# A change to a kernel

A Trainium2 kernel in raw Bass. Each change is traced through the code before it is run; then its result is given, and at the end why.

## The inputs

From the reference program:

~~~python
D_MODEL = 1024
BATCH = 1
SEQ = 1024
DEPTH = 2
CTX_LEN = 256
GRID_W = 64
ROPE_BASE = 10000.0
Q_BLOCK = 128
RMS_EPS = 1e-6
LN_EPS = 1e-5
A_WIDTH = 512
A_KERNEL = 31
B_HEADS = 4
B_HEAD_DIM = 64
B_V_DIM = 2 * B_HEAD_DIM
B_QK_COLS = B_HEADS * 2 * B_HEAD_DIM
B_WIDTH = B_HEADS * B_V_DIM
AB_IN = 2 * A_WIDTH + 2 * B_QK_COLS + B_WIDTH
AB_OUT = A_WIDTH + B_WIDTH
C_HEADS = 16
C_NOPE = 64
C_ROPE = 32
C_V = 64
C_Q_RANK = 768
C_KV_RANK = 256
C_IN = C_Q_RANK + C_KV_RANK + C_ROPE
FFN_HIDDEN = 2816
FFN_KERNEL = 3
N_EVEN = (DEPTH + 1) // 2
N_ODD = DEPTH // 2
kernel_name = 'hybrid_conv_diffattn_mla_dit_trunk'
_drawn_inputs = setup_inputs
def setup_inputs(seed: int = 0) -> dict:
    key = jax.random.key(seed)
    ks = iter(jax.random.split(key, 40))
    def nrm(shape, scale):
        return jax.random.normal(next(ks), shape, jnp.float32) * scale
    def gain(shape):
        return 1.0 + nrm(shape, 0.05)
    D = D_MODEL
    F = FFN_HIDDEN
    return {
        'x': nrm((BATCH, SEQ, D), 1.0),
        'c': nrm((BATCH, D), 1.0),
        'ctx': nrm((BATCH, CTX_LEN, D), 1.0),
        'c_ctx': nrm((D,), 1.0),
        'ada_w': nrm((DEPTH, D, 6 * D), 0.5 * D ** -0.5),
        'ada_b': nrm((DEPTH, 6 * D), 0.02),
        'norm_mix_pre': gain((DEPTH, D)),
        'norm_mix_post': gain((DEPTH, D)),
        'norm_ffn_pre': gain((DEPTH, D)),
        'norm_ffn_post': gain((DEPTH, D)),
        'ffn_w_up': nrm((DEPTH, D, 2 * F), D ** -0.5),
        'ffn_conv_w': nrm((DEPTH, FFN_KERNEL, F), FFN_KERNEL ** -0.5),
        'ffn_conv_b': nrm((DEPTH, F), 0.02),
        'ffn_w_down': nrm((DEPTH, F, D), F ** -0.5),
        'ab_w_in': nrm((N_EVEN, D, AB_IN), D ** -0.5),
        'a_conv_w': nrm((N_EVEN, A_KERNEL, A_WIDTH), A_KERNEL ** -0.5),
        'a_conv_b': nrm((N_EVEN, A_WIDTH), 0.02),
        'a_ln_g': gain((N_EVEN, A_WIDTH)),
        'a_ln_b': nrm((N_EVEN, A_WIDTH), 0.02),
        'b_lambda': nrm((N_EVEN, 4, B_HEAD_DIM), 0.1),
        'b_subln': gain((N_EVEN, B_V_DIM)),
        'ab_w_out': nrm((N_EVEN, AB_OUT, D), AB_OUT ** -0.5),
        'c_w_in': nrm((N_ODD, D, C_IN), D ** -0.5),
        'c_q_norm': gain((N_ODD, C_Q_RANK)),
        'c_kv_norm': gain((N_ODD, C_KV_RANK)),
        'c_w_uq': nrm((N_ODD, C_Q_RANK, C_HEADS * (C_NOPE + C_ROPE)), C_Q_RANK ** -0.5),
        'c_w_ukv': nrm((N_ODD, C_KV_RANK, C_HEADS * (C_NOPE + C_V)), C_KV_RANK ** -0.5),
        'c_w_out': nrm((N_ODD, C_HEADS * C_V, D), (C_HEADS * C_V) ** -0.5),
    }
def setup_inputs(seed=0):
    import zlib
    import numpy as np
    out = dict(_drawn_inputs(seed))
    spreads = {}
    factors = {'norm_mix_pre': 3.671,
     'norm_ffn_post': 2.856,
     'ffn_conv_b': 7.992,
     'a_conv_b': 7.653,
     'a_ln_g': 5.226,
     'a_ln_b': 8.0,
     'b_lambda': 7.274,
     'b_subln': 3.791,
     'c_q_norm': 8.0,
     'c_kv_norm': 3.805}
    for name, (base, spread) in spreads.items():
        noise = np.random.default_rng([zlib.crc32(name.encode()), seed]).standard_normal(out[name].shape)
        drawn = base * np.exp(spread * noise) if base else spread * noise
        out[name] = jnp.asarray(drawn.astype(out[name].dtype))
    for name, factor in factors.items():
        out[name] = (out[name] * factor).astype(out[name].dtype)
    return out
~~~

## The kernel

This version passes the check below. Parts that the changes do not touch are left out, as marked.

~~~python
import math
from collections import namedtuple
from contextlib import ExitStack, contextmanager
import numpy as np
import concourse.bass as bass
from concourse import mybir
F32 = mybir.dt.float32
F32R = mybir.dt.float32r
ALU = mybir.AluOpType
ACT = mybir.ActivationFunctionType
AX = mybir.AxisListType
P = 128
BANK = 512
BLOCK = 32
D = 1024
KD = D // P
SEQ = 1024
CTX = 256
T = SEQ + CTX
XT = SEQ // P
TT = T // P
GRID_W = 64
ROPE_BASE = 10000.0
RMS_EPS = 1e-6
LN_EPS = 1e-5
A_WIDTH = 512
A_KERNEL = 31
B_HEADS = 4
# ... lines 29 to 39 left out
MIX_SHIFT, MIX_SCALE, MIX_GATE, FFN_SHIFT, FFN_SCALE, FFN_GATE = range(6)
# ... lines 41 to 43 left out
    def __init__(self, sem, ahead=0, step=1):
        self.sem, self.ahead, self.step = sem, ahead, step
# ... lines 46 to 48 left out
def stage(nc, name, signals, ahead=(), inherited=()):
# ... lines 50 to 59 left out
def exact_product(pe, out, a_hi, a_lo, b_hi, b_lo, first, last):
    pe.matmul(out, a_hi, b_hi, start=first, stop=False)
    pe.matmul(out, a_hi, b_lo, start=False, stop=False)
    return pe.matmul(out, a_lo, b_hi, start=False, stop=last)
def row(ap_1d, n=P):
    return ap_1d.rearrange("(a n) -> a n", a=1).broadcast_to([n, ap_1d.shape[0]])
def column(ap_1d):
    return ap_1d.rearrange("(k p) -> p k", p=P)
class Modulation:
    SIGNALS = ["ada0_in", "ada1_in", "ada2_in", "bias0_in", "bias1_in", "bias_clear", "ada_read", "row_done",
               "row0_stored", "row1_stored"]
    TILES = 4
    def __init__(self, nc, ctx, name, s, silu, mod, ada_w, ada_b, first, groups, width, ks, ring, ps):
        def sb(label, shape):
            return ctx.enter_context(nc.sbuf_tensor(f"{name}_{label}", shape, F32))
# ... lines 75 to 79 left out
        self.bias = sb("ada_b", [P, 2, width])
        self.rows = sb("mod_rows", [P, 2, width])
        self.ps = ps
# ... lines 83 to 90 left out
        g, part = divmod(n, self.pieces)
# ... lines 92 to 94 left out
        src = self.ada_w[layer].rearrange("(k p) n -> p k n", p=P)
# ... lines 96 to 108 left out
        g, part = divmod(n, self.pieces)
# ... lines 110 to 139 left out
        ps = ctx.enter_context(nc.psum_tensor("mod_ps", [P, BANK], F32))
        s = ctx.enter_context(stage(nc, "mod", Modulation.SIGNALS + ["cond_in", "silu_clear", "silu_done"]))
        m = Modulation(nc, ctx, "mod", s, silu, mod, ada_w, ada_b, 0, groups, BANK, 2, 3, lambda g: ps[:, :])
        block = ctx.enter_context(nc.Block())
# ... lines 144 to 154 left out
        def _(act):
            act.wait_ge(s.cond_in.sem, 32)
            act.wait_ge(s.silu_clear.sem, 1)
            act.activation(silu[:, :, 0:2], cond[:, :, :].rearrange("p r k -> p k r"), ACT.Silu)\
               .then_inc(s.silu_done.sem, 1)
        @block.tensor
        def _(pe):
            pe.wait_ge(s.silu_done.sem, 1)
            for n in range(LOADS):
                m.product(pe, n)
        @block.vector
        def _(dve):
            m.clear(dve)
            dve.memset(silu[:, :, :], 0.0).then_inc(s.silu_clear.sem, 1)
            for g in range(groups):
                m.add(dve, g)
# ... lines 171 to 173 left out
        block = ctx.enter_context(nc.Block())
        @block.sync
        def _(sp):
            for j, m in enumerate((ident, turn_a, turn_c)):
                sp.dma_start(m[:, :], consts[:, j * P:(j + 1) * P]).then_inc(s.const_in.sem, 16)
            sp.wait_ge(s.const_in.sem, 48)
class TokenTail:
    SIGNALS = ["half_set", "rows_in", "gs_done", "x0_in", "x1_in", "x2_in", "square", "rstd_step", "rstd", "post_step", "x_new",
               "x0_stored", "x1_stored", "x2_stored", "pre_step", "h_done", "h_turned", "h_hi", "h_lo"]
    def __init__(self, nc, ctx, name, s, post, pre, kinds, turns, ident):
        def sb(label, shape, dt=F32):
            return ctx.enter_context(nc.sbuf_tensor(f"{name}_{label}", shape, dt))
        self.s, self.post, self.pre, self.kinds, self.ident = s, post, pre, kinds, ident
        self.turns = turns
        self.x_in = [s.x0_in, s.x1_in, s.x2_in]
        self.x_stored = [s.x0_stored, s.x1_stored, s.x2_stored]
        self.x = sb("x", [P, 3, D])
        self.junk = sb("junk", [P, D])
        self.small = sb("small", [P, 8, TT])
        self.minus_half = sb("minus_half", [P, 1])
# ... lines 194 to 205 left out
    def kind(self, tile):
        return 0 if tile < XT else 1
# ... lines 208 to 230 left out
    def store_x(self, sp, turn, dst):
        s = self.s
        sp.wait_ge(s.x_new.sem, turn + 1)
        sp.dma_start(dst, self.x[:, turn % 3, :]).then_inc(self.x_stored[turn % 3].sem, 16)
# ... lines 235 to 272 left out
    def split_vector(self, dve, turn, hi, lo):
        s = self.s
        for b in range(2):
            dve.wait_ge(s.h_hi.sem, 2 * turn + b + 1)
            dve.tensor_tensor(lo[:, 4 * b:4 * b + 4, :],
                              self.turned[:, b, :].rearrange("p (k n) -> p k n", n=P),
                              hi[:, 4 * b:4 * b + 4, :].bitcast(F32), ALU.subtract).then_inc(s.h_lo.sem, 1)
# ... lines 280 to 299 left out
    def split_scalar(self, act, turn, hi):
        s = self.s
        for b in range(2):
            act.wait_ge(s.h_turned.sem, 2 * turn + b + 1)
            act.activation(hi[:, 4 * b:4 * b + 4, :], self.turned[:, b, :].rearrange("p (k n) -> p k n", n=P),
                           ACT.Copy).then_inc(s.h_hi.sem, 1)
# ... lines 306 to 310 left out
        ss, ms, rstd = (self.small[:, at + j, turn:turn + 1] for j in range(3))
# ... lines 312 to 333 left out
        block = ctx.enter_context(nc.Block())
        @block.sync
        def _(sp):
            def load_x(t):
                if t < TT:
                    tail.load_x(sp, t, x[t * P:(t + 1) * P, :] if t < XT
                                else ctx_rows[(t - XT) * P:(t - XT + 1) * P, :])
            tail.load_rows(sp)
            for t in range(TT):
                load_x(t)
        @block.scalar
        def _(act):
            act.wait_ge(s.gs_done.sem, 2)
            for t in range(TT + 1):
                if t < TT:
                    tail.pre_scalar(act, t)
                if t >= 1:
                    tail.split_scalar(act, t - 1, h_hi[:, :, (t - 1) * P:t * P])
# ... lines 352 to 360 left out
        def _(pool):
            tail.prepare_gpsimd(pool)
            for t in range(TT):
                tail.pre_gpsimd(pool, t)
        @block.tensor
        def _(pe):
            for t in range(TT):
                tail.turn_tensor(pe, t)
def project_conv_diff(nc, h_hi, h_lo, conv_out, qk, v_rows, w_in, conv_w, conv_b, cos, sin, turn):
    chunks = token_chunks(T)
# ... lines 371 to 374 left out
    AT = A_WIDTH // P
# ... lines 376 to 381 left out
        def sb(label, shape, dt=F32):
            return ctx.enter_context(nc.sbuf_tensor(f"ab_{label}", shape, dt))
        raw = sb("raw", [P, 2, KD, P])
        w_hi = sb("w_hi", [P, 2, KD, P], F32R)
        w_lo = sb("w_lo", [P, 2, KD, P], F32R)
# ... lines 387 to 395 left out
        part = sb("part", [P, SEQ])
# ... lines 397 to 407 left out
        block = ctx.enter_context(nc.Block())
# ... lines 409 to 416 left out
            def load(piece):
                if piece >= 2:
                    sp.wait_ge(s.w_ready.sem, piece - 1)
                a = columns(piece)
                sp.dma_start(raw[:, piece % 2, :, :], w_tiles[:, :, a:a + P]).then_inc(raw_in[piece % 2].sem, 16)
# ... lines 422 to 438 left out
            def weights(piece):
                if piece >= 2:
                    act.wait_ge(full[piece % 2].sem, NC * (piece // 2))
                hi(piece, w_hi[:, piece % 2, :, :])
# ... lines 443 to 503 left out
            def weights(piece):
                lo(piece, w_hi[:, piece % 2, :, :], w_lo[:, piece % 2, :, :])
# ... lines 506 to 542 left out
            def rest(i, j):
                dve.wait_ge(s.qk_hi_done.sem, 2 * i + j + 1)
                dve.tensor_tensor(qk_t[:, j, :].bitcast(F32R), qk_t[:, j, :], qk_hi[:, j, :].bitcast(F32), ALU.subtract)\
                   .then_inc(s.qk_lo_done.sem, 1)
# ... lines 547 to 676 left out
def ffn(nc, name, tokens, h_hi, h_lo, y_sum, w_up, conv_w, conv_b, w_down, residual=None):
    chunks = token_chunks(tokens)
    NC = len(chunks)
    TT = tokens // P
# ... lines 681 to 688 left out
        def sb(label, shape, dt=F32):
            return ctx.enter_context(nc.sbuf_tensor(f"{name}_{label}", shape, dt))
# ... lines 691 to 693 left out
        w_hi = sb("w_hi", [P, 4, D], F32R)
        w_lo = sb("w_lo", [P, 4, D], F32R)
# ... lines 696 to 713 left out
        block = ctx.enter_context(nc.Block())
# ... lines 715 to 818 left out
            def split(kind, tile, piece, back):
                dve.wait_ge(s.w_hi_done, piece + 1)
                dve.tensor_tensor(w_lo[:, kind, :], raw[:, kind, :], w_hi[:, kind, :].bitcast(F32),
                                  ALU.subtract).then_inc(s.w_ready, 1)
# ... lines 823 to 866 left out
            def _(pool):
                tail.prepare_gpsimd(pool)
                for t in range(TT):
                    tail.post_gpsimd(pool, t)
# ... lines 871 to 919 left out
def diff_attention(nc, o_heads, qk, v_rows, lam_vecs, ident, silu, mod, ada_w, ada_b, ada_first):
# ... lines 921 to 925 left out
    chunks = token_chunks(T)
# ... lines 927 to 954 left out
    with ExitStack() as ctx:
        def sb(label, shape, dt=F32):
            return ctx.enter_context(nc.sbuf_tensor(f"da_{label}", shape, dt))
# ... lines 958 to 979 left out
        block = ctx.enter_context(nc.Block())
        NEG_MAX, SUMS, INVERSE, FACTOR = 0, 2, 4, 6
# ... lines 982 to 1173 left out
class OutWeights:
    SIGNALS = ["w0_in", "w1_in", "w_hi_done", "w_ready"]
    def __init__(self, nc, ctx, name, w_out, raw=None):
        self.w_out = w_out
        self.hi = ctx.enter_context(nc.sbuf_tensor(f"{name}_w_hi", [P, KD, D], F32R))
        self.lo = ctx.enter_context(nc.sbuf_tensor(f"{name}_w_lo", [P, KD, D], F32R))
        self.raw = raw if raw is not None else ctx.enter_context(nc.sbuf_tensor(f"{name}_raw", [P, 2, D], F32))
    def load(self, sp, s, k):
        if k >= 2:
            sp.wait_ge(s.w_ready.sem, k - 1)
        sp.dma_start(self.raw[:, k % 2, :], self.w_out[k * P:(k + 1) * P, :])\
          .then_inc((s.w0_in, s.w1_in)[k % 2].sem, 16)
    def split_scalar(self, act, s, k):
        act.wait_ge((s.w0_in, s.w1_in)[k % 2].sem, 16 * (k // 2 + 1))
        act.activation(self.hi[:, k, :], self.raw[:, k % 2, :], ACT.Copy).then_inc(s.w_hi_done.sem, 1)
    def split_vector(self, dve, s, k):
# ... lines 1190 to 1330 stand in the diff
        w_hi, w_lo = weights.hi, weights.lo
        y = weights.raw
        ps = ctx.enter_context(nc.psum_tensor(f"{name}_ps", [P, 2, D], F32))
        s = ctx.enter_context(stage(nc, name, TokenTail.SIGNALS + ["y_full", "y_copied", "w_hi_done", "w_ready"]))
        tail = TokenTail(nc, ctx, name, s, post, pre, 2 if tokens > SEQ else 1, N, ident)
        block = ctx.enter_context(nc.Block())
        @block.sync
        def _(sp):
            tail.load_rows(sp)
            for t in range(2):
# ... lines 1341 to 1347 left out
        def _(pe):
            for t in range(N + 2):
                if t < N:
                    if t >= 2:
                        pe.wait_ge(s.y_copied.sem, t - 1)
                    rows = slice(t * P, (t + 1) * P)
                    if t == 0 and split_here:
                        for k in range(KD):
                            pe.wait_ge(s.w_ready.sem, k + 1)
                            for half in range(2):
                                cols = slice(half * BANK, (half + 1) * BANK)
                                mm = exact_product(pe, ps[:, 0, cols], y_hi[:, k, rows], y_lo[:, k, rows],
                                                   w_hi[:, k, cols], w_lo[:, k, cols], k == 0, k == KD - 1)
                        mm.then_inc(s.y_full.sem, 1)
                        continue
                    for half in range(2):
                        cols = slice(half * BANK, (half + 1) * BANK)
# ... lines 1365 to 1367 left out
                    mm.then_inc(s.y_full.sem, 1)
# ... lines 1369 to 1371 left out
        def _(act):
            if split_here:
                for k in range(KD):
                    act.activation(w_hi[:, k, :], y[:, k, :], ACT.Copy).then_inc(s.w_hi_done.sem, 1)
            act.wait_ge(s.gs_done.sem, tail.kinds * 2)
            for t in range(N + 2):
                if t < N:
                    act.wait_ge(s.y_full.sem, t + 1)
                    if t >= 2:
                        act.wait_ge(s.x_new.sem, t - 1)
                    act.activation(y[:, t % 2, :], ps[:, t % 2, :], ACT.Copy).then_inc(s.y_copied.sem, 1)
                    act.wait_ge(s.y_copied.sem, t + 1)
# ... lines 1384 to 1389 left out
        def _(dve):
            if split_here:
                for k in range(KD):
                    dve.wait_ge(s.w_hi_done.sem, k + 1)
# ... lines 1394 to 1412 left out
def project_latents(nc, y_sum, post, pre, x_old, x_new, w_in, q_gain, kv_gain, cq, ckv, k_pe, ident):
    N = TT
    splits = ((0, BANK), (BANK, C_Q_RANK - BANK), (C_Q_RANK, C_IN - C_Q_RANK))
    LATENTS = C_Q_RANK + C_KV_RANK
# ... lines 1417 to 1419 left out
    with ExitStack() as ctx:
        def sb(label, shape, dt=F32):
            return ctx.enter_context(nc.sbuf_tensor(f"lat_{label}", shape, dt))
        w_hi = sb("w_hi", [P, KD, C_IN], F32R)
        w_lo = sb("w_lo", [P, KD, C_IN], F32R)
        h_hi = sb("h_hi", [P, 2, KD, P], F32R)
        h_lo = sb("h_lo", [P, 2, KD, P], F32R)
# ... lines 1427 to 1429 left out
        gains = sb("gains", [P, LATENTS])
        small = sb("latent_norms", [P, 6, N])
        ps = ctx.enter_context(nc.psum_tensor("lat_ps", [P, 3, BANK], F32))
# ... lines 1433 to 1439 left out
        block = ctx.enter_context(nc.Block())
# ... lines 1441 to 1443 left out
        shares = {0: range(0, 3), 1: range(3, 6), 2: range(6, KD)}
# ... lines 1445 to 1585 left out
    for dst, src in ((k[0], k_parts[0]), (q[0], q_parts[0]), (q[1], q_parts[1]), (k[1], k_parts[1])):
        sp.dma_start(dst[0:C_NOPE, :].bitcast(F32), src[h * C_NOPE:(h + 1) * C_NOPE, :]).then_inc(signal, 16)
    first = C_HEADS * C_NOPE + h * C_ROPE
    for dst, src in zip(q, q_parts):
        sp.dma_start(dst[C_NOPE:C_NOPE + C_ROPE, :].bitcast(F32), src[first:first + C_ROPE, :]).then_inc(signal, 16)
def load_positions(sp, k, k_parts, signal):
    for dst, src in zip(k, k_parts):
# ... lines 1593 to 1607 left out
    N = len(items)
# ... lines 1609 to 1615 left out
        def sb(label, shape, dt=F32):
            return ctx.enter_context(nc.sbuf_tensor(f"up_{label}", shape, dt))
        cq_hi, cq_lo = (sb(f"cq_{n}", [P, CK, SEQ], F32R) for n in ("hi", "lo"))
        ckv_hi, ckv_lo = (sb(f"ckv_{n}", [P, KK, T], F32R) for n in ("hi", "lo"))
        wkv_hi, wkv_lo = (sb(f"wkv_{n}", [P, KK, 2, C_HEADS * C_V], F32R) for n in ("hi", "lo"))
        wq_hi, wq_lo = (sb(f"wq_{n}", [P, WSLOTS, CK, P], F32R) for n in ("hi", "lo"))
# ... lines 1622 to 1627 left out
        out_hi, out_lo = (sb(f"out_{n}", [P, 2, T], F32R) for n in ("hi", "lo"))
# ... lines 1629 to 1634 left out
        x_in, w_in = (s.x0_in, s.x1_in), (s.w0_in, s.w1_in)
        hi_stored, lo_stored = (s.hi0_stored, s.hi1_stored), (s.lo0_stored, s.lo1_stored)
        block = ctx.enter_context(nc.Block())
# ... lines 1638 to 1654 left out
        def tile_of(kind, j):
            return 3 * j if kind == "pe" else j // 2 * 3 + 1 + j % 2
# ... lines 1657 to 1911 left out
def latent_attention(nc, y_hi, y_lo, q_parts, k_parts, v_rows, ident, w_raw, w_out, q_first, k_first, first_in):
# ... lines 1913 to 1917 left out
    chunks = token_chunks(T)
# ... lines 1919 to 1934 left out
    with ExitStack() as ctx:
        def sb(label, shape, dt=F32):
            return ctx.enter_context(nc.sbuf_tensor(f"mla_{label}", shape, dt))
        qs = q_first, [sb(f"q_{n}", [HD, SEQ], F32R) for n in ("hi", "lo")]
        ks = k_first, [sb(f"k_{n}", [HD, T], F32R) for n in ("hi", "lo")]
# ... lines 1940 to 1946 left out
        sums = sb("sums", [P, UNITS])
# ... lines 1948 to 1955 left out
        block = ctx.enter_context(nc.Block())
# ... lines 1957 to 2137 left out
        def _(pool):
            def spread(p):
# ... lines 2140 to 2142 left out
                pool.tensor_copy(inv_rows[:, p % 2, :].rearrange("p (a b) -> p a b", b=C_V),
                                 inv[:, 2 * p:2 * p + 2].rearrange("p (a b) -> p a b", b=1)
                                 .broadcast_to([P, 2, C_V])).then_inc(s.inv_spread.sem, 1)
            spread(0)
            for p in range(PAIRS):
# ... lines 2148 to 2154 left out
                hi, lo = (y[rows, h // 2, j * 2 * P:(j + 1) * 2 * P] for y in (y_hi, y_lo))
                src = o_t[rows, p % 2, :, :].rearrange("p t q -> p (t q)")
                pool.wait_ge(s.o_done.sem, p + 1)
                pool.tensor_copy(hi, src).then_inc(s.y_rounded.sem, 1)
                pool.wait_ge(s.y_rounded.sem, p + 1)
                pool.tensor_tensor(lo, src, hi.bitcast(F32), ALU.subtract).then_inc(s.y_done.sem, 1)
# ... lines 2161 to 2164 left out
def trunk(nc, i, consts, ropes, out):
# ... lines 2166 to 2168 left out
    conv_out = scratch("conv", A_WIDTH, T)
    qk = [scratch(f"qk_{part}", 4 * B_HEADS * B_DIM, T) for part in ("hi", "lo")]
    v_rows = scratch("v", T, A_WIDTH)
    def mods(layer, part, kinds=2):
        first = (layer * 6 + part) * D
        return [mod[r, first:first + D] for r in range(kinds)]
    x = i.x[0]
    ctx_rows = i.ctx[0]
    with ExitStack() as ctx:
        def sb(label, shape, dt=F32):
            return ctx.enter_context(nc.sbuf_tensor(label, shape, dt))
        ident, turn_a, turn_c = (sb(n, [P, P]) for n in ("ident", "turn_a", "turn_c"))
# ... lines 2181 to 2183 left out
        with ExitStack() as layer0:
            h_hi = layer0.enter_context(nc.sbuf_tensor("h_hi0", [P, KD, T], F32R))
            h_lo = layer0.enter_context(nc.sbuf_tensor("h_lo0", [P, KD, T], F32R))
            first_norm(nc, h_hi, h_lo, x, ctx_rows,
                       (mods(0, MIX_SCALE), mods(0, MIX_SHIFT), i.norm_mix_pre[0]), ident)
            project_conv_diff(nc, h_hi, h_lo, conv_out, qk, v_rows, i.ab_w_in[0], i.a_conv_w[0], i.a_conv_b[0],
                              ropes[0], ropes[1], turn_a)
        o_heads = scratch("o_heads", A_WIDTH, T)
        diff_attention(nc, o_heads, qk, v_rows, i.b_lambda[0], ident, silu, mod, i.ada_w, i.ada_b, 2 * D)
        def old_rows(t):
            return x[t * P:(t + 1) * P, :] if t < XT else ctx_rows[(t - XT) * P:(t - XT + 1) * P, :]
        x1, x2, x3 = (scratch(n, T, D) for n in ("x1", "x2", "x3"))
        def tile_of(rows):
            return lambda t: rows[t * P:(t + 1) * P, :]
# ... lines 2198 to 2209 stand in the diff
                layer0.close()
                cq, ckv, k_pe = scratch("cq", C_Q_RANK, SEQ), scratch("ckv", C_KV_RANK, T), scratch("k_pe", C_ROPE, T)
                project_latents(nc, y_sum, (mods(0, FFN_GATE), i.norm_ffn_post[0]),
                                (mods(1, MIX_SCALE), mods(1, MIX_SHIFT), i.norm_mix_pre[1]), tile_of(x1),
                                tile_of(x2), i.c_w_in[0], i.c_q_norm[0], i.c_kv_norm[0], cq, ckv, k_pe, ident)
        q_parts = [scratch(f"mla_q_{part}", C_HEADS * (C_NOPE + C_ROPE), SEQ) for part in ("hi", "lo")]
        k_parts = [scratch(f"mla_k_{part}", C_HEADS * C_NOPE + C_ROPE, T) for part in ("hi", "lo")]
        mla_v = scratch("mla_v", T, C_HEADS * C_V)
        with ExitStack() as layer1:
            first_head = ExitStack()
            q_first, k_first = ([first_head.enter_context(nc.sbuf_tensor(f"{name}_first_{part}", [C_NOPE + C_ROPE, n],
# ... lines 2221 to 2225 left out
            y_hi = layer1.enter_context(nc.sbuf_tensor("y_hi1", [P, KD, SEQ], F32R))
            y_lo = layer1.enter_context(nc.sbuf_tensor("y_lo1", [P, KD, SEQ], F32R))
            with ExitStack() as projection:
                w_raw = projection.enter_context(nc.sbuf_tensor("out1_raw", [P, KD, D], F32))
# ... lines 2230 to 2232 left out
                weights = OutWeights(nc, projection, "out1", i.c_w_out[0], w_raw)
# ... lines 2234 to 2236 left out
            with nc.sbuf_tensor("y_sum1", [P, XT, D], F32, side="right") as y_sum:
# ... lines 2238 to 2243 left out
        half = dims // 4
# ... lines 2245 to 2270 left out
~~~

## The check

Each version is built for the chip and then run in the instruction-level simulator with its race detector on. The run must end, and the outputs must be finite and agree with the reference within bounds. A version can fail by a data race, a semaphore race, a deadlock, NaN or inf, wrong values, a read of memory that it has not written, or a refusal by the build. The simulator fills memory that was never written with NaN and refuses most reads of bytes that still belong to an earlier tile.

## Change 1, to the kernel above

~~~diff
--- before.py
+++ after.py
@@ -1190,141 +1190,378 @@
         dve.wait_ge(s.w_hi_done.sem, k + 1)
         dve.tensor_tensor(self.lo[:, k, :], self.raw[:, k % 2, :], self.hi[:, k, :].bitcast(F32), ALU.subtract)\
            .then_inc(s.w_ready.sem, 1)
-def join_conv_diff(nc, y_hi, y_lo, conv_out, o_heads, ln_g, ln_b, subln, weights):
-    CHUNK = 256
-    chunks = [(a, CHUNK) for a in range(0, T, CHUNK)]
-    shares = [range(2 * c, min(2 * c + 2, KD)) for c in range(len(chunks))]
+def join_project(nc, y_hi, y_lo, conv_out, o_heads, ln_g, ln_b, subln, w_out, post, pre, x_old, x_new, ident):
     AT = A_WIDTH // P
+    N = TT
+    LEAD = 2
+    NORMS = B_HEADS + 1
+    X, H, F, JUNK = 2, 5, 6, 7
+    gate_rows, post_gain = post
+    scale_rows, shift_rows, pre_gain = pre
+    SS, MS, RSTD = 0, 1, 2
+    POST, PRE = 0, 3
+    def kind(t):
+        return 0 if t < XT else 1
     with ExitStack() as ctx:
         def sb(label, shape, dt=F32):
-            return ctx.enter_context(nc.sbuf_tensor(f"join_{label}", shape, dt))
-        u = sb("u", [P, 2, AT, CHUNK])
-        o = sb("o", [P, 2, B_HEADS, CHUNK])
-        u_sq = sb("u_sq", [P, 2, AT, CHUNK])
-        o_sq = sb("o_sq", [P, 2, B_HEADS, CHUNK])
-        std = sb("std", [P, 1 + B_HEADS, CHUNK])
+            return ctx.enter_context(nc.sbuf_tensor(f"out0_{label}", shape, dt))
+        work = sb("work", [P, 8, D])
+        w_hi, w_lo = (sb(f"w_{n}", [P, KD, D], F32R) for n in ("hi", "lo"))
+        uo = sb("uo", [P, 2, KD, P])
+        sq = sb("sq", [P, KD, P])
+        gates = sb("gates", [P, 2, D])
+        cols = sb("cols", [P, 2, 2, KD])
+        gain_col = sb("gain_col", [P, KD])
+        gains = sb("gains", [P, 2 * AT + 1])
+        ms = sb("ms", [P, N, NORMS])
+        rstd = sb("rstd", [P, N, NORMS])
+        small = sb("small", [P, 6, N])
         ones = sb("ones", [P, P])
-        eps = sb("eps", [P, 2])
-        gains = sb("gains", [P, 2 * AT + 1])
-        ps = ctx.enter_context(nc.psum_tensor("join_ps", [P, 2 + B_HEADS, BANK], F32))
-        s = ctx.enter_context(stage(nc, "join", [
-            "small_in", "set", "subln_scaled", "u0_in", "u1_in", "o0_in", "o1_in", "sum_full", "centred", "u_squared",
-            "o_squared", "var_full", "ms_full", "u_std", "o_std", "u_rstd", "o_rstd", "u_normed", "o_normed",
-            "silu_done", "y_hi", "y_lo"] + OutWeights.SIGNALS))
-        u_in, o_in = [s.u0_in, s.u1_in], [s.o0_in, s.o1_in]
+        minus_half = sb("minus_half", [P, NORMS])
+        ps = ctx.enter_context(nc.psum_tensor("out0_ps", [P, 2, D], F32))
+        turned_ps = ctx.enter_context(nc.psum_tensor("out0_turned", [P, 2, BANK], F32))
+        sums_ps = ctx.enter_context(nc.psum_tensor("out0_sums", [P, BANK], F32))
+        head_ps = ctx.enter_context(nc.psum_tensor("out0_heads", [P, BANK], F32))
+        mean_ps, stat_ps, line_ps = sums_ps[:, 0:P], sums_ps[:, P:P + NORMS], sums_ps[:, 2 * P:3 * P]
+        s = ctx.enter_context(stage(nc, "out0", [
+            "uo0_in", "uo1_in", "small_in", "w0_in", "w1_in", "w2_in", "w3_in", "w4_in", "w5_in", "w6_in", "w7_in", "cols_in", "gates_in", "gain_in", "x0_in", "x1_in", "x2_in",
+            "x0_stored", "x1_stored", "x2_stored", "set", "half_set", "w_hi_done", "w_ready", "cols_done", "gates_done",
+            "mean_full", "centred", "squared", "stat_full", "ms_done", "rstd_done", "spread", "normed", "silu_done",
+            "y_hi_done", "y_ready", "y_full", "y_copied", "post_squared", "post_ms", "post_rstd", "post_step",
+            "x_done", "pre_squared", "pre_ms", "pre_rstd", "h_done", "h_turned", "f_done", "h_hi", "h_lo"]))
+        uo_in = [s.uo0_in, s.uo1_in]
+        w_in = [s.w0_in, s.w1_in, s.w2_in, s.w3_in, s.w4_in, s.w5_in, s.w6_in, s.w7_in]
+        x_in, x_stored = [s.x0_in, s.x1_in, s.x2_in], [s.x0_stored, s.x1_stored, s.x2_stored]
         block = ctx.enter_context(nc.Block())
+        def tokens(t):
+            return slice(t * P, (t + 1) * P)
+        def stat(at, part, t):
+            return small[:, at + part, t:t + 1]
         @block.sync
         def _(sp):
+            def inputs(t):
+                if t >= N:
+                    return
+                if t >= 2:
+                    sp.wait_ge(s.y_ready.sem, t - 1)
+                for src, a in ((conv_out, 0), (o_heads, AT)):
+                    sp.dma_start(uo[:, t % 2, a:a + AT, :], src.rearrange("(k p) n -> p k n", p=P)[:, :, tokens(t)])\
+                      .then_inc(uo_in[t % 2].sem, 16)
+            def load_x(t):
+                if t >= N:
+                    return
+                if t < 3:
+                    sp.wait_ge(s.w_ready.sem, X + t + 1)
+                else:
+                    sp.wait_ge(x_stored[t % 3].sem, 16 * (t // 3))
+                    sp.wait_ge(s.h_done.sem, t - 2)
+                sp.dma_start(work[:, X + t % 3, :], x_old(t)).then_inc(x_in[t % 3].sem, 16)
+            def store_x(t):
+                sp.wait_ge(s.x_done.sem, t + 1)
+                sp.dma_start(x_new(t), work[:, X + t % 3, :]).then_inc(x_stored[t % 3].sem, 16)
+            def weights(k):
+                sp.dma_start(work[:, k, :], w_out[k * P:(k + 1) * P, :]).then_inc(w_in[k].sem, 16)
+            inputs(0)
             sp.dma_start(gains[:, 0:AT], column(ln_g), allow_slow_non_contiguous=True).then_inc(s.small_in.sem, 16)
-            sp.dma_start(gains[:, AT:2 * AT], column(ln_b), allow_slow_non_contiguous=True)\
-              .then_inc(s.small_in.sem, 16)
+            sp.dma_start(gains[:, AT:2 * AT], column(ln_b), allow_slow_non_contiguous=True).then_inc(s.small_in.sem, 16)
             sp.dma_start(gains[:, 2 * AT:], column(subln)).then_inc(s.small_in.sem, 16)
-            for c, (a, n) in enumerate(chunks):
-                if c >= 2:
-                    sp.wait_ge(s.y_lo.sem, 8 * (c - 1))
-                sp.dma_start(u[:, c % 2, :, 0:n], conv_out.rearrange("(k p) n -> p k n", p=P)[:, :, a:a + n])\
-                  .then_inc(u_in[c % 2].sem, 16)
-                sp.dma_start(o[:, c % 2, :, 0:n], o_heads.rearrange("(k p) n -> p k n", p=P)[:, :, a:a + n])\
-                  .then_inc(o_in[c % 2].sem, 16)
-                for k in shares[c]:
-                    weights.load(sp, s, k)
+            for k in range(2):
+                weights(k)
+            inputs(1)
+            for k in range(2, KD):
+                weights(k)
+            for r in range(2):
+                sp.dma_start(cols[:, r, 0, :], column(scale_rows[r]), allow_slow_non_contiguous=True)\
+                  .then_inc(s.cols_in.sem, 16)
+                sp.dma_start(cols[:, r, 1, :], column(shift_rows[r]), allow_slow_non_contiguous=True)\
+                  .then_inc(s.cols_in.sem, 16)
+            sp.dma_start(gain_col[:, :], column(pre_gain), allow_slow_non_contiguous=True).then_inc(s.cols_in.sem, 16)
+            inputs(2)
+            for r in range(2):
+                sp.dma_start(gates[:, r, :], row(gate_rows[r])).then_inc(s.gates_in.sem, 16)
+            for t in range(3):
+                load_x(t)
+            sp.wait_ge(s.w_ready.sem, KD)
+            sp.dma_start(work[:, JUNK, :], row(post_gain)).then_inc(s.gain_in.sem, 16)
+            for t in range(1, N + 1):
+                inputs(t + 2)
+                store_x(t - 1)
+                load_x(t + 2)
+            for j in range(3):
+                sp.wait_ge(x_stored[j].sem, 16 * len(range(j, N, 3)))
         @block.tensor
         def _(pe):
+            def mean(t):
+                if t >= N:
+                    return
+                pe.wait_ge(uo_in[t % 2].sem, 32 * (t // 2 + 1))
+                if t:
+                    pe.wait_ge(s.normed.sem, 2 * t)
+                for k in range(AT):
+                    mm = pe.matmul(mean_ps, ones[:, :], uo[:, t % 2, k, :], start=k == 0, stop=k == AT - 1)
+                mm.then_inc(s.mean_full.sem, 1)
+            def sums(t):
+                if t >= N:
+                    return
+                pe.wait_ge(s.squared.sem, 2 * t + 2)
+                for j in range(B_HEADS):
+                    pe.matmul(stat_ps[:, j:j + 1], sq[:, AT + j, :], ones[:, 0:1], start=True, stop=True)
+                for k in range(AT):
+                    mm = pe.matmul(stat_ps[:, B_HEADS:NORMS], sq[:, k, :], ones[:, 0:1], start=k == 0, stop=k == AT - 1)
+                mm.then_inc(s.stat_full.sem, 1)
+            def spread(t):
+                if t >= N:
+                    return
+                pe.wait_ge(s.rstd_done.sem, t + 1)
+                pe.transpose(line_ps, rstd[:, t, B_HEADS:NORMS].broadcast_to([P, P]), ident[:, :])
+                for j in range(B_HEADS):
+                    mm = pe.transpose(head_ps[:, j * P:(j + 1) * P], rstd[:, t, j:j + 1].broadcast_to([P, P]), ident[:, :])
+                mm.then_inc(s.spread.sem, 1)
+            def step(t, k, half):
+                cols_ = slice(half * BANK, (half + 1) * BANK)
+                return exact_product(pe, ps[:, t % 2, cols_], y_hi[:, k, tokens(t)], y_lo[:, k, tokens(t)],
+                                     w_hi[:, k, cols_], w_lo[:, k, cols_], k == 0, k == KD - 1)
+            def turn(t):
+                pe.wait_ge(s.h_done.sem, t + 1)
+                if t:
+                    pe.wait_ge(s.f_done.sem, t)
+                for k in range(KD):
+                    mm = pe.transpose(turned_ps[:, k // 4, k % 4 * P:(k % 4 + 1) * P], work[:, H, k * P:(k + 1) * P],
+                                      ident[:, :])
+                mm.then_inc(s.h_turned.sem, 1)
             pe.wait_ge(s.set.sem, 1)
-            for c, (a, n) in enumerate(chunks):
-                b = c % 2
-                pe.wait_ge(u_in[b].sem, 16 * (c // 2 + 1))
-                if c:
-                    pe.wait_ge(s.centred.sem, AT * c)
-                for k in range(AT):
-                    mm = pe.matmul(ps[:, 0, 0:n], ones[:, :], u[:, b, k, 0:n], start=k == 0, stop=k == AT - 1)
-                mm.then_inc(s.sum_full.sem, 1)
-                for k in range(B_HEADS):
-                    pe.wait_ge(s.o_squared.sem, B_HEADS * c + k + 1)
-                    if c:
-                        pe.wait_ge(s.o_std.sem, B_HEADS * (c - 1) + k + 1)
-                    pe.matmul(ps[:, 2 + k, 0:n], ones[:, :], o_sq[:, b, k, 0:n], start=True, stop=True)\
-                      .then_inc(s.ms_full.sem, 1)
-                if c:
-                    pe.wait_ge(s.u_std.sem, c)
-                for k in range(AT):
-                    pe.wait_ge(s.u_squared.sem, AT * c + k + 1)
-                    mm = pe.matmul(ps[:, 1, 0:n], ones[:, :], u_sq[:, b, k, 0:n], start=k == 0, stop=k == AT - 1)
-                mm.then_inc(s.var_full.sem, 1)
+            for t in range(LEAD):
+                mean(t)
+                sums(t)
+                spread(t)
+            for t in range(N + 2):
+                if t >= 2:
+                    turn(t - 2)
+                if t >= N:
+                    continue
+                pe.wait_ge(s.y_ready.sem, t + 1)
+                if t >= 2:
+                    pe.wait_ge(s.y_copied.sem, t - 1)
+                if t == 0:
+                    for k in range(KD):
+                        pe.wait_ge(s.w_ready.sem, k + 1)
+                        for half in range(2):
+                            mm = step(t, k, half)
+                        if k == 2:
+                            mean(LEAD)
+                        if k == 5:
+                            sums(LEAD)
+                    mm.then_inc(s.y_full.sem, 1)
+                    spread(LEAD)
+                    continue
+                for k in range(KD):
+                    step(t, k, 0)
+                    if k == 3:
+                        mean(t + LEAD)
+                for k in range(KD):
+                    mm = step(t, k, 1)
+                    if k == 2:
+                        sums(t + LEAD)
+                mm.then_inc(s.y_full.sem, 1)
+                spread(t + LEAD)
         @block.scalar
         def _(act):
+            def weights(k):
+                act.wait_ge(w_in[k].sem, 16)
+                act.activation(w_hi[:, k, :], work[:, k, :], ACT.Copy).then_inc(s.w_hi_done.sem, 1)
+            def square_heads(t):
+                if t >= N:
+                    return
+                act.wait_ge(uo_in[t % 2].sem, 32 * (t // 2 + 1))
+                if t:
+                    act.wait_ge(s.stat_full.sem, t)
+                act.activation(sq[:, AT:KD, :], uo[:, t % 2, AT:KD, :], ACT.Square).then_inc(s.squared.sem, 1)
+            def square_line(t):
+                if t >= N:
+                    return
+                act.wait_ge(s.centred.sem, t + 1)
+                act.activation(sq[:, 0:AT, :], uo[:, t % 2, 0:AT, :], ACT.Square).then_inc(s.squared.sem, 1)
+            def finish(t):
+                if t >= N:
+                    return
+                act.wait_ge(s.normed.sem, 2 * t + 2)
+                for k in range(AT):
+                    act.activation(uo[:, t % 2, k, :], uo[:, t % 2, k, :], ACT.Silu, scale=gains[:, k:k + 1],
+                                   bias=gains[:, AT + k:AT + k + 1]).then_inc(s.silu_done.sem, 1)
+                act.wait_ge(s.silu_done.sem, AT * (t + 1))
+                act.activation(y_hi[:, :, tokens(t)], uo[:, t % 2, :, :], ACT.Copy).then_inc(s.y_hi_done.sem, 1)
+            def copy(t):
+                act.wait_ge(s.y_full.sem, t + 1)
+                if t >= 2:
+                    act.wait_ge(s.x_done.sem, t - 1)
+                act.activation(work[:, t % 2, :], ps[:, t % 2, :], ACT.Copy).then_inc(s.y_copied.sem, 1)
+                act.wait_ge(s.y_copied.sem, t + 1)
+                if t:
+                    act.wait_ge(s.pre_squared.sem, t - 1)
+                else:
+                    act.wait_ge(s.gates_done.sem, 2)
+                act.activation(work[:, JUNK, :], work[:, t % 2, :], ACT.Square, accum_out=stat(POST, SS, t))\
+                   .then_inc(s.post_squared.sem, 1)
+            def square_x(t):
+                act.wait_ge(s.x_done.sem, t + 1)
+                act.wait_ge(s.post_squared.sem, t + 1)
+                act.activation(work[:, JUNK, :], work[:, X + t % 3, :], ACT.Square, accum_out=stat(PRE, SS, t))\
+                   .then_inc(s.pre_squared.sem, 1)
+            def modulated(t):
+                act.wait_ge(s.h_turned.sem, t + 1)
+                if t:
+                    act.wait_ge(s.h_lo.sem, t)
+                else:
+                    act.wait_ge(s.cols_done.sem, 4)
+                for k in range(KD):
+                    ins = act.activation(work[:, F, k * P:(k + 1) * P], turned_ps[:, k // 4, k % 4 * P:(k % 4 + 1) * P],
+                                         ACT.Identity, scale=cols[:, kind(t), 0, k:k + 1],
+                                         bias=cols[:, kind(t), 1, k:k + 1])
+                ins.then_inc(s.f_done.sem, 1)
+                act.wait_ge(s.f_done.sem, t + 1)
+                act.activation(y_hi[:, :, tokens(t)], work[:, F, :].rearrange("p (k n) -> p k n", n=P), ACT.Copy)\
+                   .then_inc(s.h_hi.sem, 1)
             act.wait_ge(s.small_in.sem, 48)
-            act.wait_ge(s.set.sem, 3)
-            for c, (a, n) in enumerate(chunks):
-                b = c % 2
-                act.wait_ge(o_in[b].sem, 16 * (c // 2 + 1))
-                if c >= 2:
-                    act.wait_ge(s.y_lo.sem, 8 * (c - 1))
-                for k in range(B_HEADS):
-                    act.activation(o_sq[:, b, k, 0:n], o[:, b, k, 0:n], ACT.Square).then_inc(s.o_squared.sem, 1)
-                for k in range(AT):
-                    act.wait_ge(s.centred.sem, AT * c + k + 1)
-                    act.activation(u_sq[:, b, k, 0:n], u[:, b, k, 0:n], ACT.Square).then_inc(s.u_squared.sem, 1)
-                for k in range(B_HEADS):
-                    act.wait_ge(s.ms_full.sem, B_HEADS * c + k + 1)
-                    if c:
-                        act.wait_ge(s.o_normed.sem, B_HEADS * (c - 1) + k + 1)
-                    act.activation(std[:, 1 + k, 0:n], ps[:, 2 + k, 0:n], ACT.Sqrt, scale=1.0 / P,
-                                   bias=eps[:, 1:2]).then_inc(s.o_std.sem, 1)
-                act.wait_ge(s.var_full.sem, c + 1)
-                if c:
-                    act.wait_ge(s.u_normed.sem, AT * c)
-                act.activation(std[:, 0, 0:n], ps[:, 1, 0:n], ACT.Sqrt, scale=1.0 / A_WIDTH, bias=eps[:, 0:1])\
-                   .then_inc(s.u_std.sem, 1)
-                for k in range(B_HEADS):
-                    act.wait_ge(s.o_normed.sem, B_HEADS * c + k + 1)
-                    act.activation(y_hi[:, AT + k, a:a + n], o[:, b, k, 0:n], ACT.Copy).then_inc(s.y_hi.sem, 1)
-                for k in range(AT):
-                    act.wait_ge(s.u_normed.sem, AT * c + k + 1)
-                    act.activation(u_sq[:, b, k, 0:n], u[:, b, k, 0:n], ACT.Silu, scale=gains[:, k:k + 1],
-                                   bias=gains[:, AT + k:AT + k + 1]).then_inc(s.silu_done.sem, 1)
-                for k in range(AT):
-                    act.wait_ge(s.silu_done.sem, AT * c + k + 1)
-                    act.activation(y_hi[:, k, a:a + n], u_sq[:, b, k, 0:n], ACT.Copy).then_inc(s.y_hi.sem, 1)
-                for k in shares[c]:
-                    weights.split_scalar(act, s, k)
+            square_heads(0)
+            square_line(0)
+            weights(0)
+            weights(1)
+            finish(0)
+            square_heads(1)
+            weights(2)
+            square_line(1)
+            for k in range(3, KD):
+                weights(k)
+            for t in range(N + 3):
+                if 1 <= t < N + 1:
+                    copy(t - 1)
+                square_heads(t + LEAD)
+                finish(t + 1)
+                square_line(t + LEAD)
+                if 1 <= t < N + 1:
+                    square_x(t - 1)
+                if 2 <= t < N + 2:
+                    modulated(t - 2)
         @block.vector
         def _(dve):
+            def weights(k):
+                dve.wait_ge(s.w_hi_done.sem, k + 1)
+                dve.tensor_tensor(w_lo[:, k, :], work[:, k, :], w_hi[:, k, :].bitcast(F32), ALU.subtract)\
+                   .then_inc(s.w_ready.sem, 1)
+            def spread_over(ap):
+                return ap.rearrange("p (a n) -> p a n", a=1).broadcast_to([P, AT, P])
+            def centre(t):
+                if t >= N:
+                    return
+                dve.wait_ge(s.mean_full.sem, t + 1)
+                part = uo[:, t % 2, 0:AT, :]
+                dve.scalar_tensor_tensor(out=part, in0=spread_over(mean_ps), scalar=-1.0 / A_WIDTH, in1=part,
+                                         op0=ALU.mult, op1=ALU.add).then_inc(s.centred.sem, 1)
+            def mean_squares(t):
+                if t >= N:
+                    return
+                dve.wait_ge(s.stat_full.sem, t + 1)
+                dve.tensor_scalar(ms[:, t, 0:B_HEADS], stat_ps[:, 0:B_HEADS], 1.0 / P, RMS_EPS, ALU.mult, ALU.add)
+                dve.tensor_scalar(ms[:, t, B_HEADS:NORMS], stat_ps[:, B_HEADS:NORMS], 1.0 / A_WIDTH, LN_EPS,
+                                  ALU.mult, ALU.add).then_inc(s.ms_done.sem, 1)
+            def normalise(t):
+                if t >= N:
+                    return
+                dve.wait_ge(s.spread.sem, t + 1)
+                line, heads = uo[:, t % 2, 0:AT, :], uo[:, t % 2, AT:KD, :]
+                dve.tensor_tensor(line, line, spread_over(line_ps), ALU.mult).then_inc(s.normed.sem, 1)
+                dve.scalar_tensor_tensor(out=heads, in0=heads, scalar=gains[:, 2 * AT:],
+                                         in1=head_ps[:, :].rearrange("p (k n) -> p k n", n=P), op0=ALU.mult,
+                                         op1=ALU.mult).then_inc(s.normed.sem, 1)
+            def split(t):
+                if t >= N:
+                    return
+                dve.wait_ge(s.y_hi_done.sem, t + 1)
+                dve.tensor_tensor(y_lo[:, :, tokens(t)], uo[:, t % 2, :, :], y_hi[:, :, tokens(t)].bitcast(F32),
+                                  ALU.subtract).then_inc(s.y_ready.sem, 1)
+            def prepare():
+                dve.wait_ge(s.cols_in.sem, 80)
+                for r in range(2):
+                    c = cols[:, r, 0, :]
+                    dve.tensor_scalar(c, c, 1.0, None, ALU.add).then_inc(s.cols_done.sem, 1)
+                    dve.wait_ge(s.cols_done.sem, 2 * r + 1)
+                    dve.tensor_tensor(c, c, gain_col[:, :], ALU.mult).then_inc(s.cols_done.sem, 1)
+                dve.wait_ge(s.gates_in.sem, 32)
+                dve.wait_ge(s.gain_in.sem, 16)
+                for r in range(2):
+                    g = gates[:, r, :]
+                    dve.tensor_tensor(g, g, work[:, JUNK, :], ALU.mult).then_inc(s.gates_done.sem, 1)
+                dve.wait_ge(s.gates_done.sem, 2)
+            def residual(t):
+                y, x = work[:, t % 2, :], work[:, X + t % 3, :]
+                dve.wait_ge(s.post_rstd.sem, t + 1)
+                dve.scalar_tensor_tensor(out=y, in0=y, scalar=stat(POST, RSTD, t), in1=gates[:, kind(t), :],
+                                         op0=ALU.mult, op1=ALU.mult).then_inc(s.post_step.sem, 1)
+                dve.wait_ge(s.post_step.sem, t + 1)
+                dve.wait_ge(x_in[t % 3].sem, 16 * (t // 3 + 1))
+                dve.tensor_tensor(x, x, y, ALU.add).then_inc(s.x_done.sem, 1)
+            def norm(t):
+                dve.wait_ge(s.pre_rstd.sem, t + 1)
+                dve.wait_ge(s.h_turned.sem, t) if t else dve.wait_ge(s.w_ready.sem, H + 1)
+                dve.tensor_scalar(work[:, H, :], work[:, X + t % 3, :], stat(PRE, RSTD, t), None, ALU.mult)\
+                   .then_inc(s.h_done.sem, 1)
+            def rest(t):
+                dve.wait_ge(s.h_hi.sem, t + 1)
+                dve.tensor_tensor(y_lo[:, :, tokens(t)], work[:, F, :].rearrange("p (k n) -> p k n", n=P),
+                                  y_hi[:, :, tokens(t)].bitcast(F32), ALU.subtract).then_inc(s.h_lo.sem, 1)
             dve.memset(ones[:, :], 1.0).then_inc(s.set.sem, 1)
-            dve.memset(eps[:, 0:1], LN_EPS).then_inc(s.set.sem, 1)
-            dve.memset(eps[:, 1:2], RMS_EPS).then_inc(s.set.sem, 1)
             dve.wait_ge(s.small_in.sem, 48)
             dve.tensor_scalar(gains[:, 2 * AT:], gains[:, 2 * AT:], 1.0 - LAMBDA_INIT, None, ALU.mult)\
-               .then_inc(s.subln_scaled.sem, 1)
-            dve.wait_ge(s.subln_scaled.sem, 1)
-            for c, (a, n) in enumerate(chunks):
-                b = c % 2
-                dve.wait_ge(s.sum_full.sem, c + 1)
-                for k in range(AT):
-                    part = u[:, b, k, 0:n]
-                    dve.scalar_tensor_tensor(out=part, in0=ps[:, 0, 0:n], scalar=-1.0 / A_WIDTH, in1=part,
-                                             op0=ALU.mult, op1=ALU.add).then_inc(s.centred.sem, 1)
-                for k in range(B_HEADS):
-                    dve.wait_ge(s.o_std.sem, B_HEADS * c + k + 1)
-                    dve.reciprocal(std[:, 1 + k, 0:n], std[:, 1 + k, 0:n]).then_inc(s.o_rstd.sem, 1)
-                for k in range(B_HEADS):
-                    dve.wait_ge(s.o_rstd.sem, B_HEADS * c + k + 1)
-                    part = o[:, b, k, 0:n]
-                    dve.scalar_tensor_tensor(out=part, in0=part, scalar=gains[:, 2 * AT:], in1=std[:, 1 + k, 0:n],
-                                             op0=ALU.mult, op1=ALU.mult).then_inc(s.o_normed.sem, 1)
-                dve.wait_ge(s.u_std.sem, c + 1)
-                dve.reciprocal(std[:, 0, 0:n], std[:, 0, 0:n]).then_inc(s.u_rstd.sem, 1)
-                dve.wait_ge(s.u_rstd.sem, c + 1)
-                for k in range(AT):
-                    part = u[:, b, k, 0:n]
-                    dve.tensor_tensor(part, part, std[:, 0, 0:n], ALU.mult).then_inc(s.u_normed.sem, 1)
-                for m in range(8):
-                    dve.wait_ge(s.y_hi.sem, 8 * c + m + 1)
-                    k, src = (AT + m, o) if m < B_HEADS else (m - B_HEADS, u_sq)
-                    dve.tensor_tensor(y_lo[:, k, a:a + n], src[:, b, k % AT, 0:n],
-                                      y_hi[:, k, a:a + n].bitcast(F32), ALU.subtract).then_inc(s.y_lo.sem, 1)
-                for k in shares[c]:
-                    weights.split_vector(dve, s, k)
+               .then_inc(s.set.sem, 1)
+            dve.wait_ge(s.set.sem, 2)
+            centre(0)
+            mean_squares(0)
+            weights(0)
+            weights(1)
+            normalise(0)
+            split(0)
+            centre(1)
+            weights(2)
+            mean_squares(1)
+            for k in range(3, KD):
+                weights(k)
+            for t in range(N + 3):
+                normalise(t + 1)
+                centre(t + LEAD)
+                if 1 <= t < N + 1:
+                    residual(t - 1)
+                split(t + 1)
+                mean_squares(t + LEAD)
+                if t == 0:
+                    prepare()
+                if 1 <= t < N + 1:
+                    norm(t - 1)
+                if 2 <= t < N + 2:
+                    rest(t - 2)
+        @block.gpsimd
+        def _(pool):
+            pool.memset(minus_half[:, :], -0.5).then_inc(s.half_set.sem, 1)
+            pool.wait_ge(s.half_set.sem, 1)
+            def inverse_roots(t):
+                if t >= N:
+                    return
+                pool.wait_ge(s.ms_done.sem, t + 1)
+                pool.tensor_tensor(rstd[:, t, :], ms[:, t, :], minus_half[:, :], ALU.pow).then_inc(s.rstd_done.sem, 1)
+            def inverse_root(t, at, squared, ms_done, rstd_done):
+                pool.wait_ge(squared.sem, t + 1)
+                pool.tensor_scalar(stat(at, MS, t), stat(at, SS, t), 1.0 / D, RMS_EPS, ALU.mult, ALU.add)\
+                    .then_inc(ms_done.sem, 1)
+                pool.wait_ge(ms_done.sem, t + 1)
+                pool.tensor_tensor(stat(at, RSTD, t), stat(at, MS, t), minus_half[:, 0:1], ALU.pow)\
+                    .then_inc(rstd_done.sem, 1)
+            inverse_roots(0)
+            inverse_roots(1)
+            for t in range(N + 1):
+                if t:
+                    inverse_root(t - 1, POST, s.post_squared, s.post_ms, s.post_rstd)
+                if t:
+                    inverse_root(t - 1, PRE, s.pre_squared, s.pre_ms, s.pre_rstd)
+                inverse_roots(t + LEAD)
 def project_out(nc, name, y_hi, y_lo, tokens, weights, post, pre, x_old, x_new, ident, split_here=False):
     N = tokens // P
     with ExitStack() as ctx:
@@ -2198,12 +2435,9 @@
         with ExitStack() as layer0:
             y_hi = layer0.enter_context(nc.sbuf_tensor("y_hi0", [P, KD, T], F32R))
             y_lo = layer0.enter_context(nc.sbuf_tensor("y_lo0", [P, KD, T], F32R))
-            with ExitStack() as projection:
-                weights = OutWeights(nc, projection, "out0", i.ab_w_out[0])
-                join_conv_diff(nc, y_hi, y_lo, conv_out, o_heads, i.a_ln_g[0], i.a_ln_b[0], i.b_subln[0], weights)
-                project_out(nc, "out0", y_hi, y_lo, T, weights, (mods(0, MIX_GATE), i.norm_mix_post[0]),
-                            (mods(0, FFN_SCALE), mods(0, FFN_SHIFT), i.norm_ffn_pre[0]), old_rows, tile_of(x1),
-                            ident)
+            join_project(nc, y_hi, y_lo, conv_out, o_heads, i.a_ln_g[0], i.a_ln_b[0], i.b_subln[0], i.ab_w_out[0],
+                         (mods(0, MIX_GATE), i.norm_mix_post[0]),
+                         (mods(0, FFN_SCALE), mods(0, FFN_SHIFT), i.norm_ffn_pre[0]), old_rows, tile_of(x1), ident)
             with nc.sbuf_tensor("y_sum0", [P, TT, D], F32, side="right") as y_sum:
                 ffn(nc, "ffn0", T, y_hi, y_lo, y_sum, i.ffn_w_up[0], i.ffn_conv_w[0], i.ffn_conv_b[0],
                     i.ffn_w_down[0])
~~~

### Trace

1. The hunks in order.
- Hunk 1 removes `join_conv_diff`, with its `join_*` buffers, `join_ps` and `std`/`eps`, and adds `join_project`. New SBUF: `work` (8 slots), `w_hi`/`w_lo`, `uo` (2 slots), `sq`, `gates`, `cols`, `gain_col`, `ms`, `rstd`, `small`, `minus_half`. New PSUM: `ps`, `turned_ps`, `sums_ps`, `head_ps`. There are 52 signals.
- SP: input, weight, constant and x loads, plus x stores. PE: `mean`, `sums`, `spread`, `step`, `turn`. ACT: squares, `finish`, `copy`, `square_x`, `modulated`. DVE: `centre` to `rest`. Pool: the inverse roots.
- Hunk 2: the caller drops `OutWeights` and `project_out` for layer 0 and calls `join_project`.

2. Space. PSUM: `ps` takes 4 banks, `turned_ps` 2, `sums_ps` 1, `head_ps` 1, so exactly 8. SBUF bytes per partition: y_hi0+y_lo0 81920, work 32768, weights 65536, uo 8192, sq 4096, gates 8192, the small ones 128+32+36+200+200+240+512+20 = 1368. The sum is 202072. Three [P,P] constants add 1536, giving 203608. The limit is about 212992. The allocation of `silu` is left out; even [P,KD,P] would add 4096, giving 207704, which leaves 5288. It fits on what is printed.

3. Sums bank: can PE write it while DVE reads it, since mean, stat and line share one bank? `mean(t)` waits `normed` 2t, so both reads of `normalise(t-1)` are over. `sums(t)` waits `squared` 2t+2, and its second part comes from `square_line`, which waits `centred` t+1, so the `mean_ps` read is over. `spread(t)` waits `rstd_done` t+1, from `ms_done` t+1, after the stat reads. `head_ps` is covered by the same `normed` wait. Closed for t=0, 1, 9.

4. Does `start` clear another open group? Each matmul group in this bank finishes before the next opens. The `step` groups interrupted by `mean` or `sums` lie in the banks of `ps`. The Trainium skill's PSUM page limits the clear to the bank and quadrants written. Closed.

5. Start-up order. DVE centre(0) follows mean(0); ACT line(0) follows it; sums(0), DVE mean_squares(0), pool, spread(0). DVE weights(0), (1) come before normalise(0), and ACT issues its weights 0 and 1 before finish(0), so they supply each other. `normed`=2 frees mean(1) and finish(0). ACT heads(1) needs `stat_full` 1; line(1) needs `centred` 2; DVE centre(1) precedes its weights(2), and ACT weights(2) precedes line(1). sums(1) needs `squared` 4. spread(1) needs `rstd_done` 2. No cycle.

6. PE t=0: k=0..2 need `w_ready` 3, then mean(2) needs `uo_in[0]` 64 (SP `inputs(2)`, waits `y_ready` 1) and `normed` 4 (DVE normalise(1), after its weights 3..7, which need only ACT). sums(2) after k=5 needs `squared` 6: ACT heads(2) (`stat_full` 2), finish(1) (`normed` 4), line(2) (`centred` 3). spread(2) needs `ms_done` 3: DVE split(1) needs `y_hi_done` 2, set by finish(1). Closed.

7. PE t=1 and t=2. mean(3) needs `uo_in[1]` 64, from SP inputs(3) after `y_ready` 2; SP before it needs only `w_ready` 8. spread(3) needs pool inverse_roots(3), behind inverse_root(0, PRE), which needs `pre_squared` 1, from square_x(0), from `x_done` 1, from residual(0), from `post_rstd` 1, from copy(0), from `y_full` 1. None needs PE beyond t=1's products. At t=2 turn(0) needs `h_done` 1: norm(0) follows `pre_rstd` 1. mean(4) needs inputs(4), behind store_x(0) and load_x(3), which need `x_done` 1 and `h_done` 1. ACT modulated(0) needs `h_turned` 1. A middle trip repeats this. Last: PE turn(9) at t=11, ACT and DVE serve tile 9 in trips 10 and 11, pool in trip 10, SP stores 9 in trip 10. The final store counts are 64, 48, 48. Counts match.

8. `work` slots, which first hold weights. x(0..2) overwrite slots 2..4 after `w_ready` 3..5. Gain goes to slot 7 after 8. H (slot 5) waits `w_ready` 6. copy(0) writes slot 0 after `y_full` 1, which needs `w_ready` 8. F (slot 6) is written after `h_turned` 1, behind `h_done` 1, issued on DVE after weights(7); VectorE is strict FIFO by the Trainium skill. copy(t≥2) waits `x_done` t-1. x reload waits its store and `h_done` t-2, which also covers the `square_x` read. Closed.

9. JUNK. `copy(t)` waits `pre_squared` t-1, yet square_x(t-1) raises it to t. At t=1 the wait is 0. Is square_x(0)'s write unordered with post-square(1)? Between them stands `act.wait_ge(s.y_copied.sem, t + 1)`, met only when the Copy of copy(1) completes, an ACT instruction queued after square_x(0). The Trainium skill's PSUM page calls the ScalarE queue strict FIFO, and nothing reads JUNK after the gates. The too-small number is harmless provided the detector credits that order. At t=0 `gates_done` 2 guards the gain row.

10. Unsignalled first instructions: `mean_squares` raises `ms_done` only on its second write, `modulated` raises `f_done` only on its eighth. Each rests on same-engine FIFO completion; no reordering exists on these two engines. The residual doubt is small.

11. y_hi/y_lo reuse: modulated(t) overwrites tile t after `h_turned` t+1, from turn(t), issued on PE after step(t); matmuls finish in program order. `rest(t)` follows `h_hi`. F is rewritten after `h_lo` t, `turned_ps` after `f_done` t, H after `h_turned` t, `ps` after `y_copied` t-1, `sq` after `stat_full` t, `uo` after `y_ready` t-1. All close.

12. Operands. `centre` and `normalise` each take one PSUM and one SBUF tensor; PSUM writes come only from PE, fp32. GpSimd touches only SBUF. The spread transposes have a step-0 input, [P,1] broadcast to [P,P]; the result has each token's rstd in every partition, as the channel-major `uo` needs. Two SBUF inputs on DVE always start at partition 0.

13. Values and first writes. Head mean square 1/P + RMS_EPS, line 1/A_WIDTH + LN_EPS, subln scaled by 1-LAMBDA_INIT before `set` 2. `cols` holds (1+scale)·gain and shift with feature kP+p, the layout of the transposed blocks. `cols_in` 80 = 5 DMAs, `gates_in` 32, `small_in` 48, `uo_in` 32 per tile. `kind(t)` switches at 8. The `mod` rows are produced by earlier blocks whose closing lines are left out. Each semaphore has one raising engine or ordered DMAs, and each weight has its own semaphore.

14. Weighing. No fault found. The riskiest access is the JUNK rewrite in `copy(1)`, closed by the `y_copied` wait behind ACT's FIFO; next comes the SBUF total with the unseen `silu`. A data race is the leading alternative. A pass is forecast.

Verdict before the run: it passes the check (chance of passing: 80 in 100).

### Result

The version passed the check. It also gave the right result on a Trainium2 chip.

## Why change 1 passed

A near version failed with a semaphore race:

~~~text
SemaphoreRace: SP (I-5557) waits for semaphore $103 out0_w_in >= 16, which can be met by SP (I-5550) (incremented it to 16) and also by SP (I-5555) (incremented it to 64): on hardware the wait may pass after either.
~~~

From that version to this one:

~~~diff
--- before.py
+++ after.py
@@ -1225,5 +1225,5 @@
         mean_ps, stat_ps, line_ps = sums_ps[:, 0:P], sums_ps[:, P:P + NORMS], sums_ps[:, 2 * P:3 * P]
         s = ctx.enter_context(stage(nc, "out0", [
-            "uo0_in", "uo1_in", "small_in", "w_in", "cols_in", "gates_in", "gain_in", "x0_in", "x1_in", "x2_in",
+            "uo0_in", "uo1_in", "small_in", "w0_in", "w1_in", "w2_in", "w3_in", "w4_in", "w5_in", "w6_in", "w7_in", "cols_in", "gates_in", "gain_in", "x0_in", "x1_in", "x2_in",
             "x0_stored", "x1_stored", "x2_stored", "set", "half_set", "w_hi_done", "w_ready", "cols_done", "gates_done",
             "mean_full", "centred", "squared", "stat_full", "ms_done", "rstd_done", "spread", "normed", "silu_done",
@@ -1231,4 +1231,5 @@
             "x_done", "pre_squared", "pre_ms", "pre_rstd", "h_done", "h_turned", "f_done", "h_hi", "h_lo"]))
         uo_in = [s.uo0_in, s.uo1_in]
+        w_in = [s.w0_in, s.w1_in, s.w2_in, s.w3_in, s.w4_in, s.w5_in, s.w6_in, s.w7_in]
         x_in, x_stored = [s.x0_in, s.x1_in, s.x2_in], [s.x0_stored, s.x1_stored, s.x2_stored]
         block = ctx.enter_context(nc.Block())
@@ -1260,6 +1261,5 @@
                 sp.dma_start(x_new(t), work[:, X + t % 3, :]).then_inc(x_stored[t % 3].sem, 16)
             def weights(k):
-                sp.dma_start(work[:, k, :], w_out[k * P:(k + 1) * P, :]).then_inc(s.w_in.sem, 16)
-                sp.wait_ge(s.w_in.sem, 16 * (k - 2)) if k >= 3 else None
+                sp.dma_start(work[:, k, :], w_out[k * P:(k + 1) * P, :]).then_inc(w_in[k].sem, 16)
             inputs(0)
             sp.dma_start(gains[:, 0:AT], column(ln_g), allow_slow_non_contiguous=True).then_inc(s.small_in.sem, 16)
@@ -1368,5 +1368,5 @@
         def _(act):
             def weights(k):
-                act.wait_ge(s.w_in.sem, 16 * (k + 1))
+                act.wait_ge(w_in[k].sem, 16)
                 act.activation(w_hi[:, k, :], work[:, k, :], ACT.Copy).then_inc(s.w_hi_done.sem, 1)
             def square_heads(t):
~~~

The near version broke at the weight load. In this version SP issues all eight loads without waiting between them, so several are in flight, and ACT must know which slot of `work` has landed.

In this version `weights(k)` on SP raises `w_in[k].sem`, and ACT waits `act.wait_ge(w_in[k].sem, 16)`. One DMA raises each semaphore, once, to 16, so no other load can meet the wait.

The near version put all eight loads on `w_in`. SP waited `16 * (k - 2)` only after issuing load k. At k=3 that is a wait for 16 with four loads issued. The message says exactly this: the wait for 16 can be met by the increment to 16 and by the one to 64, the fourth load's. ACT's `16 * (k + 1)` used the same shared count; that it could pass early on a chip is likely, not run.

The rule comes from the message and from the Trainium skill's page on DMA bandwidth and descriptors: a later DMA's early engine completions can fill the count, and the page's remedy is one semaphore per in-flight slot.

The shared semaphores that remain are waited at full totals: `small_in` 48, `cols_in` 80, `gates_in` 32, and `uo_in` 32 per tile with reloads held by `y_ready`. In the old kernel `OutWeights` used two semaphores and held each reload with `w_ready`.

The trace in hindsight. The forecast was right. Step 13 touched the deciding point with "each weight has its own semaphore", but did not trace the eight loads in flight.

Step 13 is false in "Each semaphore has one raising engine or ordered DMAs": the three DMAs on `small_in`, five on `cols_in`, two on `gates_in` and two per tile on `uo_in` are unordered, and full-total waits protect them. Step 7 is false in "SP before it needs only `w_ready` 8": `inputs(2)` also waits `y_ready` 1.

The 52 signals, 202072 bytes and final counts 64, 48, 48 recount correctly. The simulator pass settles that its detector credits ACT's order for JUNK in step 9, and the build settles that space suffices. Step 2 guessed the size of `silu`; step 13 rested on left-out lines for the `mod` rows.

To carry over. When a change issues several DMAs ahead of their consumer, check for each wait whether a DMA already in flight can also raise that semaphore; each in-flight slot has its own semaphore, or the wait takes the full total of everything issued on it, or every increment that the wait does not count is ordered after the wait or after the increments that it counts.
